# A change to a kernel

A Trainium2 kernel in Tile. Each change is traced through the code before it is run; then its result is given, and at the end why.

## The inputs

From the reference program:

~~~python
D_MODEL = 1024
BATCH = 1
SEQ = 512
DEPTH = 2
CHUNK = 64
Q_BLOCK = 128
HEAD_DIM = 128
N_MIX_HEADS = D_MODEL // HEAD_DIM
MIX_WIDTH = N_MIX_HEADS * HEAD_DIM
A_HEADS = N_MIX_HEADS // 2
B_HEADS = N_MIX_HEADS - A_HEADS
C_HEADS = N_MIX_HEADS // 2
D_HEADS = N_MIX_HEADS - C_HEADS
A_HALF = HEAD_DIM // 2
A_W = A_HEADS * HEAD_DIM
B_W = B_HEADS * HEAD_DIM
C_W = C_HEADS * HEAD_DIM
D_W = D_HEADS * HEAD_DIM
CONV_W = 4
ROPE_THETA = 10000.0
RMS_EPS = 1e-6
PLE_DIM = 256
N_GROUPS = 4
EXPERTS_PER_GROUP = 4
N_EXPERTS = N_GROUPS * EXPERTS_PER_GROUP
TOP_K_IN_GROUP = 2
EXPERT_FF = D_MODEL // 2
EVEN_SPLITS = (A_W, A_W, A_W, B_W, B_W, B_W, B_W, B_HEADS, B_HEADS)
ODD_SPLITS = (C_W, C_W, C_W, C_W, C_HEADS, C_HEADS, D_W, D_W, D_W, D_HEADS)
EVEN_IN = sum(EVEN_SPLITS)
ODD_IN = sum(ODD_SPLITS)
kernel_name = 'hybrid_chunk_causal_trunk'
_first_inputs = setup_inputs
_narrow_inputs = setup_inputs
~~~

The reference program's inputs, by name, type and shape:

~~~text
x: float32 [1, 512, 1024]
p: float32 [2, 1, 512, 256]
norm_mix: float32 [2, 1024]
norm_ffn: float32 [2, 1024]
norm_final: float32 [1024]
ab_w_in: float32 [1, 1024, 3592]
ab_w_out: float32 [1, 1024, 1024]
a_lam_q1: float32 [1, 64]
a_lam_k1: float32 [1, 64]
a_lam_q2: float32 [1, 64]
a_lam_k2: float32 [1, 64]
a_subln: float32 [1, 128]
b_conv: float32 [1, 4, 1024]
b_igate_bias: float32 [1, 4]
b_fgate_bias: float32 [1, 4]
b_norm: float32 [1, 128]
cd_w_in: float32 [1, 1024, 3596]
cd_w_out: float32 [1, 1024, 1024]
c_conv: float32 [1, 4, 1536]
c_a_log: float32 [1, 4]
c_dt_bias: float32 [1, 4]
c_norm: float32 [1, 128]
d_fgate_bias: float32 [1, 4]
moe_w_group: float32 [2, 1024, 4]
moe_b_group: float32 [2, 4]
moe_w_router: float32 [2, 1024, 16]
moe_b_router: float32 [2, 16]
moe_w_gate: float32 [2, 16, 1024, 512]
moe_w_up: float32 [2, 16, 1024, 512]
moe_w_down: float32 [2, 16, 512, 1024]
ple_w_gate: float32 [2, 1024, 1024]
ple_w_proj: float32 [2, 256, 1024]
~~~

## The kernel

This version passes the check below. Parts that the changes do not touch are left out, as marked.

~~~python
import math
from contextlib import ExitStack
import concourse.bass as bass
import concourse.tile as tile
from concourse import mybir
from concourse._compat import with_exitstack
F32 = mybir.dt.float32
F32R = mybir.dt.float32r
BF = mybir.dt.bfloat16
I32 = mybir.dt.int32
AF = mybir.ActivationFunctionType
OP = mybir.AluOpType
AX = mybir.AxisListType
S = 512
DM = 1024
T = 4
KD = 8
NH = 4
HD = 128
NE = 16
FF = 512
EPS = 1e-6
NEG = -1e30
NX = 7
C_ID, C_IOTA, C_I16, C_E128, C_ONE, C_PIDX, C_GLOB = 0, 128, 256, 272, 288, 289, 296
C_MT, C_CH, C_LT, C_SEL, C_LOAD = 296, 424, 552, 680, 392
C_MN, C_COS, C_SIN, C_EVEN = 688, 1200, 1712, 1536
C_BAND, C_MP, C_MS, C_ODD, C_END = 2224, 3120, 3248, 1152, 3376
P_SUB, P_BN, P_CN, P_CB, P_CC, P_GE, P_GO, P_RB, P_END = 0, 1, 2, 3, 35, 83, 86, 89, 91
LAST = 0
EARLY, AFTER = 4, 2
RINGS = (1, 1, 1, 1, 0, 0, 0, 2, 2, 2, 3, 2, 2)
HB, XB, YB, SB = 2, 2, 2, 2
RAW, SPLIT, LOW, MORE = 3, 4, 4, 5
AHEAD = (1, 1)
PRE = 2
RB = {"v": 4, "w": 8, "c0": 10, "c1": 10}
PB = {"m": 4, "w": 4}
ODD_ORDER = ["C0", "C1", "V", "D0", "C2", "D1", "C3", ("C0", "C1"), "D2", ("D0", "C2"), "D3", ("D1", "C3"), ("D2", "D3")]
EVEN_OUT = [(0, 1, 2, 3), (4, 5, 6, 7)]
def _head(name):
    return int(name[1]) + (NH if name[0] == "D" else 0)
def _outs(heads):
    return [("out", nh, heads[i], heads[i + 1]) for nh in range(2) for i in range(0, len(heads), 2)]
def _layer_units(layer):
    if layer == 0:
        u = [("T", 2, k) for k in range(4)] + [("gates", 0)]
        for n in range(NH):
# ... lines 49 to 52 left out
        for heads in EVEN_OUT:
            u += _outs(heads)
    else:
        u = [("gates", 1)]
        for o in ODD_ORDER:
            if o == "V":
                u += [("T", 8, k) for k in range(4)]
            elif isinstance(o, tuple):
                u += _outs([_head(n) for n in o])
            else:
                u += [("F", i, int(o[1])) for i in ((0, 1, 2, 3) if o[0] == "C" else (6, 7))]
    if len(u) % 2:
        u += [("pad",)]
    for e in range(NE + 1):
        u += [(m, e, k) if e < NE else ("pad",) for m in ("gate", "up") for k in range(4)]
        u += [("down", e - 1, k) if e else ("pad",) for k in range(4)]
    u += [("p", layer), ("pp", 0), ("pp", 1)]
    for nh in range(2):
        u += [("pg", nh, k) for k in range(4)]
    return u + [("pad",)]
UNITS = _layer_units(0) + _layer_units(1)
PADS = [0]
for c in range(len(UNITS) // 2):
    PADS.append(PADS[-1] + (UNITS[2 * c] == UNITS[2 * c + 1] == ("pad",)))
FIRST = [[i for i, u in enumerate(UNITS) if u == ("gate", 0, 0)][l] // 2 for l in range(2)]
@with_exitstack
def tile_hybrid_trunk(ctx, tc, x, wst, gains, small, lam, rwt, cst, out, stop=None):
    nc = tc.nc
    def pool_(name, bufs, **k):
        return tc.tile_pool(name=name, bufs=bufs, reuse_waits="tile", **k)
    const = ctx.enter_context(pool_("const", 1))
    st = ctx.enter_context(pool_("st", 2))
    dram = ctx.enter_context(tc.tile_pool(name="dram", bufs=1, space=bass.MemoryType.DRAM))
    mm = nc.tensor.matmul
# ... lines 87 to 91 left out
    h = const.tile([128, T, DM], F32, name="h")
    sm = const.tile([128, P_END], F32, name="sm")
    cs = const.tile([128, C_GLOB], F32, name="cs")
    ident = cs[:, C_ID:C_ID + 128]
    iota = cs[:, C_IOTA:C_IOTA + 128]
    epsc = const.tile([128, 1], F32, name="epsc")
    nc.vector.memset(epsc, EPS)
    onesb = const.tile([128, 128], BF, name="onesb")
    nc.vector.memset(onesb, 1.0)
    identb = const.tile([128, 128], BF, name="identb")
    maskc = const.tile([128, 128], BF, name="maskc")
    maskq = const.tile([128, 128], BF, name="maskq")
    ltri = const.tile([128, 128], BF, name="ltri")
    sel = const.tile([36, NH], F32R, name="sel")
    class W:
# ... lines 107 to 110 left out
        next = 0
        loaded = {}
        more = None
        rings = None
        base = 0
    rawp = ctx.enter_context(pool_("rawp", RAW))
    wp = ctx.enter_context(pool_("wp", SPLIT))
    gp = ctx.enter_context(pool_("gp", 1))
    xt = [None, None]
    def transposed(cx):
        xtp = cx.enter_context(pool_("xt", 1))
        xt[:] = [xtp.tile([128, KD, S], F32R, name="xt" + i) for i in "hl"]
    def banks(cx, **n):
        W.psum = cx.enter_context(pool_("psum", 1, space=bass.MemoryType.PSUM))
        W.banks = n
        W.ring = "w"
    def pm(shape):
        return W.psum.tile(shape, F32, name="m", bufs=W.banks["m"])
    def pw(shape):
        n = W.ring if W.ring in W.banks else "w"
        return W.psum.tile(shape, F32, name=n, bufs=W.banks[n])
    def gain_bc(i, eng=None):
        g = gp.tile([128, DM], F32, name="gbc")
        (eng or nc.sync).dma_start(out=g, in_=gains[i:i + 1, :].to_broadcast([128, DM]))
        return g
    def load(src, eng=None, pool=None, c=None):
        ring = pool or rawp
        if W.rings and not pool:
            ring = W.rings[RINGS[(c - W.base - PADS[c]) % len(RINGS)]]
        r = ring.tile([128, 2, 1024], F32, name="raw")
        (eng or nc.sync).dma_start(out=r, in_=src)
        return r
    def split(src, a=None):
        hi = wp.tile([128, 1024], F32R, name="whi")
        nc.scalar.copy(hi, src)
        lo = wp.tile([128, 1024], F32R, name="wlo")
        nc.vector.tensor_sub(lo, src, hi.bitcast(F32))
        if a:
            return (hi.rearrange("p (a b) -> p a b", a=a), lo.rearrange("p (a b) -> p a b", a=a))
        return hi, lo
    def ahead(eng=None, pool=None):
        c = W.next
        if 2 * c >= len(UNITS):
            return
        W.loaded[c] = load(wst[c], eng, pool, c)
        W.next += 1
    def load_x(t):
        nc.sync.dma_start(out=h[:, t, :], in_=x[t * 128:(t + 1) * 128, :])
    load_x(0)
    nc.sync.dma_start(out=cs, in_=cst[:, :C_GLOB])
    gain = gain_bc(0)
    ahead()
    for t in range(1, T):
        load_x(t)
    nc.sync.dma_start(out=sm, in_=small)
    nc.vector.tensor_copy(identb, ident)
    def unit(kind, a=None):
        while UNITS[W.pos][0] == "pad":
            W.pos += 1
        assert UNITS[W.pos][0] == kind, (UNITS[W.pos], kind)
        c, half = divmod(W.pos, 2)
        if c not in W.loaded:
            W.next = c
            ahead()
        W.pos += 1
        return split(W.loaded[c][:, half, :], a)
    def mm3(ps, l, r, start, stop):
        mm(ps, l[0], r[0], start=start, stop=False)
        mm(ps, l[0], r[1], start=False, stop=False)
        mm(ps, l[1], r[0], start=False, stop=stop)
    def norm_tile(t, gbc, xn):
        ss = st.tile([128, 2], F32, name="nss", bufs=4)
        act(xn, h[:, t, :], AF.Square, accum_out=ss[:, 0:1])
        act(ss[:, 1:2], ss[:, 0:1], AF.Ln, bias=epsc, scale=1.0 / DM)
        act(ss[:, 0:1], ss[:, 1:2], AF.Exp, scale=-0.5)
        stt(xn, h[:, t, :], ss[:, 0:1], gbc, op0=OP.mult, op1=OP.mult)
        return xn
    def to_T(src, t):
        for half in range(2):
            ps = pw([128, 4, 128])
            for d in range(4):
                k = 4 * half + d
                nc.tensor.transpose(ps[:, d, :], src[:, k * 128:(k + 1) * 128], ident)
            o = (slice(None), slice(4 * half, 4 * half + 4), slice(t * 128, (t + 1) * 128))
            nc.scalar.copy(xt[0][o], ps)
            last = nc.vector.tensor_sub(xt[1][o], ps, xt[0][o].bitcast(F32))
        return last
    def proj_f(w, parts=1):
        ps = pm([128, S])
        for i in range(parts):
            c = slice(i * S // parts, (i + 1) * S // parts)
            for k in range(KD):
                mm3(ps[:, c], (w[0][:, k, :], w[1][:, k, :]), (xt[0][:, k, c], xt[1][:, k, c]), k == 0, k == KD - 1)
        return ps
    def proj_t(emit):
        ps = [pm([128, 512]) for _ in range(T)]
        for i in range(4):
            w = unit("T", 2)
            for t in range(T):
                c = slice(t * 128, (t + 1) * 128)
                for j in range(2):
                    k = 2 * i + j
                    mm3(ps[t], (xt[0][:, k, c], xt[1][:, k, c]), (w[0][:, j, :], w[1][:, j, :]), k == 0, k == 7)
        for t in range(T):
            emit(t, ps[t])
    def values(v):
        def emit(t, ps):
            for n in range(NH):
                nc.scalar.copy(v[n][:, t, :HD], ps[:, n * 128:(n + 1) * 128])
        proj_t(emit)
    def conv_silu(tmp, ps, wcol, o, scale=1.0):
        acc = tmp()
        act(acc, ps, AF.Copy, scale=sm[:, wcol + 3:wcol + 4])
        for j in range(1, 4):
            stt(acc[:, j:], ps[:, :S - j], sm[:, wcol + 3 - j:wcol + 4 - j], acc[:, j:], op0=OP.mult, op1=OP.add)
        e = tmp()
        nc.gpsimd.tensor_scalar(e, acc, -80.0, None, op0=OP.max)
        act(e, e, AF.Exp, scale=-1.0)
        act(e, e, AF.Ln, bias=1.0)
        act(e, e, AF.Exp, scale=-1.0)
        stt(o, acc, scale, e, op0=OP.mult, op1=OP.mult)
    def rows_split(r, rows):
        nc.vector.memset(r.bitcast(F32), 0.0)
        nc.scalar.copy(r[0:4, :], rows)
        nc.vector.tensor_sub(r[32:36, :], rows, r[0:4, :].bitcast(F32))
    def bcast(rows, n):
        ps = pw([128, S])
        mm(ps, sel[:, n:n + 1].to_broadcast([36, 128]), rows, start=True, stop=True)
        return ps
    def log_sigmoid_rows(r4, ps, r0, bias):
        f, a = r4(), r4()
        ts(f, ps[r0:r0 + 4, :], bias, None, op0=OP.add)
        ts(a, f, -1.0, None, op0=OP.mult)
        tt(a, a, f, op=OP.max)
        act(a, a, AF.Exp, scale=-1.0)
        act(a, a, AF.Ln, bias=1.0)
        stt(f, f, 0.0, a, op0=OP.min, op1=OP.subtract)
        return f, a
    def cols_of(c, rows):
        ps = pw([128, T, NH])
        for t in range(T):
            nc.tensor.transpose(ps[:, t, :], rows[:, t * 128:(t + 1) * 128], ident[:4, :4])
        nc.vector.tensor_copy(c, ps)
    def mean_ln(tmp, src, scale):
        sq = tmp()
        act(sq, src, AF.Square)
        ps = pw([128, S])
        mm(ps, cs[:, C_ONE:C_ONE + 1].to_broadcast([128, 128]), sq, start=True, stop=True)
        l = tmp()
        act(l, ps, AF.Ln, bias=epsc, scale=scale)
        return l
    def out_proj(mix):
        m = len(mix)
        for nh in range(2):
            w = [unit("out", 2) for _ in range(m // 2)]
            for t in range(T):
                c = slice(t * 128, (t + 1) * 128)
                ps = pm([128, 512])
                for j in range(m):
                    x_, w_ = mix[j], w[j // 2]
                    mm3(ps, (x_[0][:, c], x_[1][:, c]), (w_[0][:, j % 2, :], w_[1][:, j % 2, :]), j == 0, j == m - 1)
                r = slice(nh * 512, (nh + 1) * 512)
                tt(h[:, t, r], h[:, t, r], ps, op=OP.add)
    def softmax_block(p, ps, n):
        nm = st.tile([128, 4], F32, name="nm", bufs=6)
        nc.vector.reduce_max(nm[:, 0:1], ps[:, :n], axis=AX.X)
        ts(nm[:, 1:2], nm[:, 0:1], -1.0, None, op0=OP.mult)
        act(p[:, :n], ps[:, :n], AF.Exp, bias=nm[:, 1:2], accum_out=nm[:, 2:3])
        nc.vector.reciprocal(nm[:, 3:4], nm[:, 2:3])
        return p, nm[:, 3:4]
    def put_T(wt, p, i):
        ps = pw([128, 4, 128])
        for j in range(i + 1):
            nc.tensor.transpose(ps[:, j, :], p[:, j * 128:(j + 1) * 128], ident)
        nc.scalar.copy(wt[:, :i + 1, i * 128:(i + 1) * 128], ps[:, :i + 1, :])
    def put_Tj(wt, p, i):
        ps = pw([128, 4, 128])
        for j in range(i + 1):
            nc.tensor.transpose(ps[:, j, :], p[:, j * 128:(j + 1) * 128], ident)
        for j in range(i + 1):
            nc.scalar.copy(wt[j][:, i * 128:(i + 1) * 128], ps[:, j, :])
    def pv(v, wt):
        o = pw([128, S])
        for j in range(T):
            w = wt[j] if isinstance(wt, list) else wt[:, j]
            mm(o[:, j * 128:], v[:, j, :HD], w[:, j * 128:], start=(j == 0), stop=(j == T - 1))
        return o
    yrow = dram.tile([(NE + NX) * 128, DM], F32, name="yrow")
    xrow = dram.tile([S, DM], F32, name="xrow")
    def norm_T(xn, g):
        for t in range(T):
            last = to_T(norm_tile(t, g, xn()), t)
        return last
    def masks(pool):
        c2 = pool.tile([128, C_LOAD], F32, name="c2", bufs=1)
        nc.sync.dma_start(out=c2, in_=cst[:, C_MT:C_MT + C_LOAD])
        nc.vector.tensor_copy(maskq, c2[:, 0:128])
        nc.vector.tensor_copy(maskc, c2[:, 128:256])
        nc.vector.tensor_copy(ltri, c2[:, 256:384])
        nc.vector.tensor_copy(sel, c2[:36, 384:384 + NH])
    def finish(pool, src, bufs=7):
        hi = pool.tile([128, S], F32R, name="mixh", bufs=bufs)
        lo = pool.tile([128, S], F32R, name="mixl", bufs=bufs)
        nc.scalar.copy(hi, src)
        nc.vector.tensor_sub(lo, src, hi.bitcast(F32))
        return hi, lo
    banks(ctx, m=4, w=4)
    def even_mixer():
        with ExitStack() as cx:
            transposed(cx)
            with pool_("np", 4) as np_:
                turned = norm_T(lambda: np_.tile([128, DM], F32, name="xn"), gain)
# ... lines 323 to 325 left out
            tmp = lambda: mp.tile([128, S], F32, name="tmp", bufs=8)
            ce = mp.tile([128, C_EVEN], F32, name="ce", bufs=1)
# ... lines 328 to 331 left out
            acol = mp.tile([128, T, NH], F32, name="acol", bufs=1)
            ecol = mp.tile([128, T, NH], F32, name="ecol", bufs=1)
            mrs = mp.tile([36, S], F32R, name="mrs", bufs=1)
            lmb = st.tile([128, 4], F32, name="lmb", bufs=1)
            sgain = st.tile([128, 1], F32, name="sgain", bufs=1)
            nlam = lmb[:, 2:3]
            lm = mp.tile([128, 4, 64], F32, name="lm", bufs=1)
            nc.sync.dma_start(out=lm, in_=lam[None].to_broadcast([128, 4, 64]))
            lmt = mp.tile([128, 2, 64], F32, name="lmt", bufs=1)
# ... lines 341 to 348 left out
            va = [mp.tile([128, T, HD + 1], F32, name="v", bufs=6) for _ in range(NH)]
# ... lines 350 to 372 left out
            def rotated():
                qk = mp.tile([128, 2, S], F32, name="qk")
                for i in range(2):
                    ps = proj_f(unit("F", 8))
                    act(qk[:, i, :], ps, AF.Copy, scale=0.125 if i == 0 else 1.0)
                sw = mp.tile([128, 2, S], F32, name="sw", bufs=1)
                for q in range(4):
                    nc.gpsimd.dma_start(out=sw[q * 32:(q + 1) * 32], in_=qk[(q ^ 1) * 32:(q ^ 1) * 32 + 32])
                nc.gpsimd.tensor_tensor(sw, sw, sinb, op=OP.mult)
                tt(qk, qk, cosb, op=OP.mult)
                tt(qk, qk, sw, op=OP.add)
                return qk
            qkn = rotated()
            for n in range(NH):
# ... lines 387 to 389 left out
                wt = mp.tile([128, 4, S], F32, name="wt", bufs=1)
                def logits(i):
                    nk = 128 * (i + 1)
                    pr = []
                    for m in range(2):
                        ps = pw([128, S])
                        r = slice(64 * m, 64 * m + 64)
                        mm(ps[:, :nk], qk[r, 0, i * 128:(i + 1) * 128], qk[r, 1, :nk], start=True, stop=False)
                        mm(ps[:, nk - 128:nk], identb, maskc, start=False, stop=True)
                        pr.append(softmax_block(tmp(), ps, nk))
                    return pr
                nxt = logits(0)
                for i in range(T):
# ... lines 403 to 406 left out
                    c1 = st.tile([128, 1], F32, name="c1", bufs=4)
# ... lines 408 to 416 left out
            vb = [mp.tile([128, T, HD + 1], F32, name="v", bufs=6) for _ in range(NH)]
# ... lines 418 to 420 left out
            og = mp.tile([128, T, 512], F32, name="og", bufs=1)
# ... lines 422 to 426 left out
            def convolved(n):
                qk = mp.tile([128, 2, S], F32, name="qk")
                q, k = qk[:, 0, :], qk[:, 1, :]
                conv_silu(tmp, proj_f(unit("F", 8)), P_CB + 4 * n, q)
                conv_silu(tmp, proj_f(unit("F", 8)), P_CB + 4 * (NH + n), k, HD ** -0.5)
                return q, k
            nxt = convolved(0)
            for n in range(NH):
# ... lines 435 to 440 left out
                at = mp.tile([128, 4, S], F32, name="wt", bufs=1)
# ... lines 442 to 453 left out
                dn = st.tile([128, 2, T], F32, name="dn")
# ... lines 455 to 474 left out
                hi = xp.tile([128, S], F32R, name="mixh", bufs=7)
                lo = xp.tile([128, S], F32R, name="mixl", bufs=7)
# ... lines 477 to 481 left out
    def odd_mixer():
        with ExitStack() as cx:
            xp = cx.enter_context(pool_("xp", 2))
            mp = cx.enter_context(pool_("mp", 2))
            tmp = lambda: mp.tile([128, S], F32, name=W.ring, bufs=RB[W.ring])
            co = mp.tile([128, C_ODD], F32, name="co", bufs=1)
# ... lines 488 to 494 left out
            bcol = mp.tile([128, T, NH], F32, name="bcol", bufs=1)
            betc = mp.tile([128, T, NH], F32, name="betc", bufs=1)
            ktc = mp.tile([128, T, NH], F32, name="ktc", bufs=1)
            brs = mp.tile([36, S], F32R, name="brs", bufs=1)
            crs = mp.tile([36, S], F32R, name="crs", bufs=1)
# ... lines 500 to 502 left out
            ea = st.tile([4, 1], F32, name="ea", bufs=1)
# ... lines 504 to 528 left out
            def mixer_c(o_, n):
# ... lines 530 to 541 left out
                dc = st.tile([128, 2, T], F32, name="dc")
# ... lines 543 to 584 left out
                for i in range(1, 7):
# ... lines 586 to 589 left out
                    if i < 6:
                        ps = pw([128, T, 128])
                        for c in range(T):
                            mm(ps[:, c, :], blk(tv, c), blk(xs, c), start=True, stop=True)
                        tt(q3(ti), q3(ti), ps, op=OP.add)
                        ps = pw([128, T, 128])
                        for c in range(T):
                            nc.tensor.transpose(ps[:, c, :], blk(ti, c), ident)
                        nc.scalar.copy(q3(tv), ps)
                    else:
                        ps = pw([128, T, 128])
                        for c in range(T):
                            mm(ps[:, c, :], blk(xs, c), blk(tv, c), start=True, stop=True)
                        tt(q3(tv), q3(tv), ps, op=OP.add)
                u, w, tb = tmp(), tmp(), tmp()
                tt(q3(tb), q3(tv), col(betc[:, :, n]), op=OP.mult)
                ps = pw([128, T, 128])
                for c in range(T):
                    mm(ps[:, c, :], blk(tb, c), blk(vt, c), start=True, stop=True)
                nc.scalar.copy(q3(u), ps)
                tt(q3(tv), q3(tv), col(ktc[:, :, n]), op=OP.mult)
                ps = pw([128, T, 128])
                for c in range(T):
                    mm(ps[:, c, :], blk(kt, c), blk(tv, c), start=True, stop=True)
                nc.scalar.copy(q3(w), ps)
                kd = tmp()
                tt(q3(kd), q3(kt), col(dc[:, 1, :]), op=OP.mult)
                o = pw([128, T, 128])
                sn = None
                for c in range(T):
                    if c:
                        ps = pw([128, 128])
                        mm(ps, blk(w, c), sn, start=True, stop=True)
                        tt(blk(u, c), blk(u, c), ps, op=OP.subtract)
                        mm(o[:, c, :], sn, blk(qd, c), start=True, stop=False)
                    mm(o[:, c, :], blk(u, c), blk(gt, c), start=(c == 0), stop=True)
                    if c < T - 1:
                        ps = pw([128, 128])
                        mm(ps, blk(kd, c), blk(u, c), start=True, stop=True)
                        s2 = mp.tile([128, 128], F32, name="state")
                        if c:
                            stt(s2, sn, dc[:, 0, c:c + 1], ps, op0=OP.mult, op1=OP.add)
                        else:
                            nc.vector.tensor_copy(s2, ps)
                        sn = s2
# ... lines 635 to 645 left out
            def mixer_d(o_, n, vd):
                q, k = tmp(), tmp()
                act(q, proj_f(unit("F", 8)), AF.Copy, scale=HD ** -0.5)
                nc.scalar.copy(k, proj_f(unit("F", 8)))
                wt = [tmp() for _ in range(T)]
                def logits(i):
                    nk = 128 * (i + 1)
                    ps = pw([128, S])
                    mm(ps[:, :nk], q[:, i * 128:nk], k[:, :nk], start=True, stop=False)
                    mm(ps[:, :nk], sel[:, n:n + 1].to_broadcast([36, 128]), crs[:, :nk], start=False, stop=False)
                    mm(ps[:, nk - 128:nk], identb, maskq, start=False, stop=True)
                    return ps
                ps = logits(0)
# ... lines 659 to 668 left out
            for o in ODD_ORDER:
# ... lines 670 to 673 left out
                elif isinstance(o, tuple):
                    out_proj([mix.pop(n) for n in o])
                elif o[0] == "C":
                    mixer_c(o, int(o[1]))
                else:
                    mixer_d(o, int(o[1]), vd)
    def moe(cx, low, layer):
        raw = gp.tile([128, KD, 20], F32, name="rw")
        nc.gpsimd.dma_start(out=raw, in_=rwt[layer])
        lowp = low.enter_context(pool_("low", LOW))
        late = low.enter_context(pool_("late", 1))
        kp_ = cx.enter_context(pool_("kp", 1, side="right"))
        W.more = cx.enter_context(pool_("more", MORE, side="right"))
        kx = low.enter_context(pool_("kx", 1, side="right"))
        cw = kp_.tile([128, 2, T], F32, name="cw")
        rowi = kp_.tile([128, 2, T], I32, name="rowi")
        exi = kp_.tile([1, 8], I32, name="exi")
        exf = kp_.tile([1, 8], F32, name="exf")
        toki = kp_.tile([128, NE], I32, name="toki")
        tokx = kp_.tile([128, NX], F32, name="tokx")
        tokn = kp_.tile([128, 1], I32, name="tokn")
        cnt = kp_.tile([128, 1], F32, name="cnt")
        slot = kp_.tile([128, 2, T], F32, name="slot")
        wx = kp_.tile([128, 2, 2, T, NX], BF, name="wx")
        W.rings = rawp, lowp, W.more, late
        W.base = FIRST[layer] - PADS[FIRST[layer]]
        stock = [c for c in range(FIRST[layer], FIRST[layer] + len(RINGS) + 6) if UNITS[2 * c] != ("pad",)][:len(RINGS)]
        def fetch(cs_, eng):
            for c in cs_:
                W.loaded[c] = load(wst[c], eng, c=c)
        fetch(stock[:EARLY], nc.gpsimd)
        eh = kx.tile([128, 2, KD, 128], F32R, name="eh")
        el = kx.tile([128, 2, KD, 128], F32R, name="el")
        def split_x(e, src):
            for half in range(2):
                ps = pw([128, 4, 128])
                for d in range(4):
                    k = 4 * half + d
                    nc.tensor.transpose(ps[:, d, :], src[:, k * 128:(k + 1) * 128], ident)
                o = (slice(None), e % 2, slice(4 * half, 4 * half + 4))
                W.turned = nc.scalar.copy(eh[o], ps)
                nc.vector.tensor_sub(el[o], ps, eh[o].bitcast(F32))
        def xpart(e, k):
            return eh[:, e % 2, k, :], el[:, e % 2, k, :]
        def gather(idx):
            xg = kx.tile([128, DM], F32, name="xg", bufs=XB)
            ins = nc.gpsimd.indirect_dma_start(out=xg, out_offset=None, in_=xrow,
                                               in_offset=bass.IndirectOffsetOnAxis(ap=idx, axis=0))
            return xg, ins
        def tokens(at, w, n, wh):
            tp = pw([128, n])
            tt(wh, iota[:, None, None, :].to_broadcast([128, 2, T, 128]),
               at[:, :, :, None].to_broadcast([128, 2, T, 128]), op=OP.is_equal)
            for t in range(T):
                for j in range(2):
                    for m in range(2):
                        mm(tp, wh[:, j, t, :], w[:, j, m, t, :], start=(t + j + m == 0), stop=(t == T - 1 and j + m == 2))
            return tp
        with ExitStack() as rx:
            ra = ExitStack()
            rp = ra.enter_context(pool_("ra", 1))
            fetch(stock[EARLY:len(RINGS) - AFTER], nc.sync)
            rw = rp.tile([128, KD, 40], F32R, name="rws")
            nc.scalar.copy(rw[:, :, 0:20], raw)
            nc.vector.tensor_sub(rw[:, :, 20:40], raw, rw[:, :, 0:20].bitcast(F32))
            g = gain_bc(2 * layer + 1)
            xns = []
            for i in range(2):
                pair = W.more.tile([128, 2, 1024], F32, name="raw")
                for t in range(2):
                    xns.append(norm_tile(2 * i + t, g, pair[:, t, :]))
            lp = pm([128, T, 40])
            rps = pm([40, S])
            rl = rp.tile([40, S], F32, name="rl")
            for i in range(2):
                for t in range(2):
                    nc.gpsimd.dma_start(out=xrow[(2 * i + t) * 128:(2 * i + t + 1) * 128, :], in_=xns[2 * i + t])
                    split_x(t, xns[2 * i + t])
                c = slice(i * 256, (i + 1) * 256)
                for k in range(KD):
                    for j in ((0, 1) if k == 0 else (1, 0)):
                        n = 20 if j else 40
                        mm(rps[:n, c], rw[:, k, :n], (eh, el)[j][:, :, k, :], start=(k == j == 0), stop=(k == KD - 1 and j == 0))
                ts(rl[:, c], rps[:, c], sm[:40, P_RB + layer:P_RB + layer + 1], None, op0=OP.add)
            fetch(stock[len(RINGS) - AFTER:len(RINGS) - LAST], nc.sync)
            for t in range(T):
                nc.tensor.transpose(lp[:, t, :], rl[:, t * 128:(t + 1) * 128], ident[:40, :40])
            ra.close()
            rp = rx.enter_context(pool_("ro", 1))
            lg = rp.tile([128, T, 20], F32, name="lg")
            nc.vector.tensor_copy(lg, lp[:, :, 0:20])
            tt(lg, lg, lp[:, :, 20:40], op=OP.add)
            i4 = cs[:, C_I16:C_I16 + 4][:, None, :]
            def first_max(v, n, name, one):
                m = rp.tile([128, n], F32, name=name + "m")
                nc.vector.reduce_max(m, v, axis=AX.X)
                b = lambda a: a[:, :, None].to_broadcast([128, n, 4])
                ii = i4.to_broadcast([128, n, 4])
                o = rp.tile([128, n, 4], F32, name=name + "o")
                tt(o, v, b(m), op=OP.is_equal)
                tt(o, o, ii, op=OP.mult)
                f = rp.tile([128, n], F32, name=name + "f")
                nc.vector.tensor_reduce(f, o, axis=AX.X, op=OP.min)
                tt(one, ii, b(f), op=OP.is_equal)
                return m
            oa = rp.tile([128, T, 5, 4], F32, name="oa")
# ... lines 780 to 782 left out
            ev = rp.tile([128, T, 4, 4], F32, name="ev")
            o2 = rp.tile([128, T, 4, 4], F32, name="o2")
# ... lines 785 to 788 left out
            ob = rp.tile([128, T, NE], BF, name="ob")
            ob4 = ob.rearrange("p t (g e) -> p t g e", g=4)
            os_ = rp.tile([128, T, 4, 4], F32, name="os")
            tt(os_, oa[:, :, 1:5, :], o2, op=OP.add)
            tt(ob4, os_, gb, op=OP.mult)
            o12 = rp.tile([128, 2, T, NE], F32, name="o12")
            for j, o in enumerate((oa[:, :, 1:5, :], o2)):
                tt(o12[:, j].rearrange("p t (g e) -> p t g e", g=4), o, gb, op=OP.mult)
            pp = pw([128, T + 1, NE])
            for t in range(T):
                for j in range(t):
                    mm(pp[:, t, :], onesb, ob[:, j, :], start=(j == 0), stop=False)
                mm(pp[:, t, :], ltri, ob[:, t, :], start=(t == 0), stop=True)
            for j in range(T):
                mm(pp[:, T, :], onesb, ob[:, j, :], start=(j == 0), stop=(j == T - 1))
            wb = rp.tile([128, 2, 2, T, NE], BF, name="wb")
            t128 = cs[:, C_E128:C_E128 + T][:, :, None]
# ... lines 806 to 809 left out
            om = rp.tile([128, 2, T, NE], F32, name="om", bufs=3)
            pos = rp.tile([128, 2, T], F32, name="pos")
            tt(om, o12, bj(pp[:, :T, :]), op=OP.mult)
            nc.vector.reduce_sum(pos, om, axis=AX.X)
            listed = nc.vector.tensor_copy(toki, tokens(pos, wb, NE, rp.tile([128, 2, T, 128], BF, name="wh")))
            (xg0, _), (xg1, second) = [gather(toki[:, e:e + 1]) for e in range(2)]
            xg = [xg0, xg1]
            with tc.issue_after(second.ins):
                fetch(stock[len(RINGS) - LAST:], nc.gpsimd)
            with tc.issue_after(W.turned.ins), tc.issue_after(listed.ins):
                pre = [unit("gate", 2) for _ in range(SPLIT)]
            split_x(0, xg0)
            tot = rp.tile([128, NE], F32, name="tot")
            nc.vector.tensor_copy(tot, pp[:, T, :])
            ext = rp.tile([128, 2, NE], F32, name="ext")
            ts(ext[:, 0, :], tot, 128.0, None, op0=OP.is_gt)
# ... lines 826 to 829 left out
            xe = rp.tile([1, 8, NE], F32, name="xe")
# ... lines 831 to 836 left out
            rb = rp.tile([128, NE], F32, name="rb")
            tt(rb, ext[:, 1, :], ext[:, 0, :], op=OP.subtract)
            ts(rb, rb, 128.0, -128.0, op0=OP.mult, op1=OP.add)
            sums = rp.tile([128, 2, 2, T], F32, name="sums")
            for i, a in enumerate((e128, rb)):
                om = rp.tile([128, 2, T, NE], F32, name="om", bufs=3)
                tt(om, o12, a[:, None, None, :].to_broadcast([128, 2, T, NE]), op=OP.mult)
                nc.vector.reduce_sum(sums[:, i], om, axis=AX.X)
            over = rp.tile([128, 2, T], F32, name="over")
            xloc = rp.tile([128, 2, T], F32, name="xloc")
            rowf = rp.tile([128, 2, T], F32, name="rowf")
# ... lines 848 to 851 left out
            tt(rowf, rowf, sums[:, 0], op=OP.add)
            nc.vector.tensor_copy(rowi, rowf)
            ts(xloc, over, 65536.0, -65536.0, op0=OP.mult, op1=OP.add)
            tt(xloc, xloc, sums[:, 1], op=OP.add)
            eqx = rp.tile([128, 2, T, NX], F32, name="eqx")
# ... lines 857 to 859 left out
            ge = rp.tile([128, 2, T, NX], F32, name="ge")
# ... lines 861 to 869 left out
            pt = rp.tile([128, T, 4], F32, name="pt")
            m12 = rp.tile([128, 2, T], F32, name="m12")
# ... lines 872 to 876 left out
            ptop = rp.tile([128, T], F32, name="ptop")
            nc.vector.reduce_sum(ptop, pt, axis=AX.X)
            nc.vector.reciprocal(ptop, ptop)
            ee = rp.tile([128, T], F32, name="ee")
            tt(ee, m12[:, 1], m12[:, 0], op=OP.subtract)
            act(ee, ee, AF.Exp)
            er = rp.tile([128, T], F32, name="er")
            ts(er, ee, 1.0, None, op0=OP.add)
            nc.vector.reciprocal(er, er)
            tt(cw[:, 0, :], er, ptop, op=OP.mult)
            tt(cw[:, 1, :], cw[:, 0, :], ee, op=OP.mult)
        with pool_("wk", 2) as wk:
            def swiglu(g, u):
                s = wk.tile([128, FF], F32, name="sg", bufs=SB)
                ts(s, g, -80.0, None, op0=OP.max)
                act(s, s, AF.Exp, scale=-1.0)
                act(s, s, AF.Ln, bias=1.0)
                act(s, s, AF.Exp, scale=-1.0)
                tt(s, s, g, op=OP.mult)
                tt(s, s, u, op=OP.mult)
                ps = pw([128, 4, 128])
                for f in range(4):
                    nc.tensor.transpose(ps[:, f, :], s[:, f * 128:(f + 1) * 128], ident)
                return ps
            def split_h(ps):
                hh = wk.tile([128, 4, 128], F32R, name="hh", bufs=HB)
                hl = wk.tile([128, 4, 128], F32R, name="hl", bufs=HB)
                nc.scalar.copy(hh, ps)
                nc.vector.tensor_sub(hl, ps, hh.bitcast(F32))
                return hh, hl
            hs = None
            for e in range(NE + 1):
                if e < NE:
                    if e + 2 < NE:
                        xg.append(gather(toki[:, e + 2:e + 3])[0])
                    gu = []
                    for m in ("gate", "up"):
                        ps = pm([128, FF])
                        for kp in range(4):
                            w = pre.pop(0) if pre else unit(m, 2)
                            for j in range(2):
                                k = 2 * kp + j
                                mm3(ps, xpart(e, k), (w[0][:, j, :], w[1][:, j, :]), k == 0, k == 7)
                        gu.append(ps)
                        if m == "gate" and e + 1 < NE:
                            split_x(e + 1, xg[e + 1])
                    if e == 0:
                        wh = wk.tile([128, FF], F32, name="sg", bufs=SB).bitcast(BF)
                        wh = wh.rearrange("p (a t b) -> p a t b", a=2, t=T)
                        nc.vector.tensor_copy(tokx, tokens(slot, wx, NX, wh))
                        nc.vector.tensor_copy(tokn, tokx[:, 0:1])
                        nc.vector.memset(cnt, 1.0)
                    with tc.high_priority(offset=40):
                        hh, hl = split_h(swiglu(*gu))
                last, hs = hs, (hh, hl)
                if e:
                    yp = [pm([128, 512]) for _ in range(2)]
                    for f in range(4):
                        w = unit("down")
                        for nh in range(2):
                            r = slice(nh * 512, (nh + 1) * 512)
                            mm3(yp[nh], (last[0][:, f, :], last[1][:, f, :]), (w[0][:, r], w[1][:, r]), f == 0, f == 3)
                    y = wk.tile([128, DM], F32, name="y", bufs=YB)
                    for nh in range(2):
                        nc.scalar.copy(y[:, nh * 512:(nh + 1) * 512], yp[nh])
                    put = nc.scalar.dma_start(out=yrow[(e - 1) * 128:e * 128, :], in_=y)
            ahead(pool=rawp)
            ahead(pool=W.more)
            pj = [W.more.tile([128, 2, 1024], F32, name="raw") for _ in range(2)]
            with tc.issue_after(put.ins):
                for _ in range(PRE):
                    ahead(nc.scalar, W.more)
            pe_ = unit("p", 2)
            w = [unit("pp", 2) for _ in range(2)]
            for t in range(T):
                c = slice(t * 128, (t + 1) * 128)
                for nh in range(2):
                    ps = pm([128, 512])
                    for j in range(2):
                        mm3(ps, (pe_[0][:, j, c], pe_[1][:, j, c]), (w[nh][0][:, j, :], w[nh][1][:, j, :]), j == 0, j == 1)
                    nc.scalar.copy(pj[t // 2][:, t % 2, nh * 512:(nh + 1) * 512], ps)
            with tc.issue_after(put.ins):
                nx = nc.values_load(exi[0:1, NX:NX + 1], min_val=0, max_val=NX,
                                    skip_runtime_bounds_check_because="1024 places fill at most 7 further blocks")
            with tc.If(nx > 0):
                with tc.For_i(0, nx, 1) as xi:
                    ex = nc.sync.value_load(exi[0:1, bass.ds(xi, 1)], min_val=0, max_val=NE - 1)
                    xgx, _ = gather(tokn)
                    eq = wk.tile([128, NX], F32, name="eq", bufs=1)
                    ef = wk.tile([128, 1], F32, name="ef", bufs=1)
                    stt(eq, cs[:, C_IOTA:C_IOTA + NX], cnt, tokx, op0=OP.is_equal, op1=OP.mult)
                    nc.vector.reduce_sum(ef, eq, axis=AX.X)
                    nc.vector.tensor_copy(tokn, ef)
                    ts(cnt, cnt, 1.0, None, op0=OP.add)
                    src = lambda c: wst[bass.ds(ex * 6 + (FIRST[layer] + c), 1)].rearrange("o p a b -> (o p) a b")
                    raw = {}
                    def part(c, i, a=None):
                        if c not in raw:
                            raw[c] = load(src(c), pool=rawp)
                        return split(raw[c][:, i, :], a)
                    split_x(0, xgx)
                    gu = []
                    for m in range(2):
                        ps = pm([128, FF])
                        for kp in range(4):
                            w = part(2 * m + kp // 2, kp % 2, 2)
                            for j in range(2):
                                k = 2 * kp + j
                                mm3(ps, xpart(0, k), (w[0][:, j, :], w[1][:, j, :]), k == 0, k == 7)
                        gu.append(ps)
                    hh, hl = split_h(swiglu(*gu))
                    yp = [pm([128, 512]) for _ in range(2)]
                    for f in range(4):
                        w = part(10 + f // 2, f % 2)
                        for nh in range(2):
                            r = slice(nh * 512, (nh + 1) * 512)
                            mm3(yp[nh], (hh[:, f, :], hl[:, f, :]), (w[0][:, r], w[1][:, r]), f == 0, f == 3)
                    y = wk.tile([128, DM], F32, name="y", bufs=YB)
                    for nh in range(2):
                        nc.scalar.copy(y[:, nh * 512:(nh + 1) * 512], yp[nh])
                    nc.sync.dma_start(out=yrow[bass.ds(xi * 128 + NE * 128, 128), :], in_=y)
        W.more = W.rings = None
        return cw, rowi, pj
    def ple(cx, layer, cw, rowi, pj):
        mp = cx.enter_context(pool_("pl", 1))
        for t in range(T):
            for j in range(2):
                yg = mp.tile([128, DM], F32, name="yg", bufs=5)
                last = nc.gpsimd.indirect_dma_start(
                    out=yg, out_offset=None, in_=yrow,
                    in_offset=bass.IndirectOffsetOnAxis(ap=rowi[:, j, t:t + 1], axis=0))
                stt(h[:, t, :], yg, cw[:, j, t:t + 1], h[:, t, :], op0=OP.mult, op1=OP.add)
            to_T(h[:, t, :], t)
        with tc.issue_after(last.ins):
            for _ in range(AHEAD[layer]):
                ahead(nc.gpsimd)
        for nh in range(2):
            w = [unit("pg", 2) for _ in range(4)]
            for t in range(T):
                ps = pm([128, 512])
                c = slice(t * 128, (t + 1) * 128)
                for k in range(KD):
                    wk = w[k // 2]
                    mm3(ps, (xt[0][:, k, c], xt[1][:, k, c]), (wk[0][:, k % 2, :], wk[1][:, k % 2, :]), k == 0, k == 7)
                s = mp.tile([128, 512], F32, name="sg", bufs=3)
                r = slice(nh * 512, (nh + 1) * 512)
                ts(s, ps, -80.0, None, op0=OP.max)
                act(s, s, AF.Exp, scale=-1.0)
                act(s, s, AF.Ln, bias=1.0)
                act(s, s, AF.Exp, scale=-1.0)
                tt(s, s, pj[t // 2][:, t % 2, r], op=OP.mult)
                tt(h[:, t, r], h[:, t, r], s, op=OP.add)
        with tc.issue_after(last.ins):
            g = gain_bc(2 * layer + 2, nc.gpsimd)
        xn = lambda: mp.tile([128, DM], F32, name="yg", bufs=5)
        if layer:
            for t in range(T):
                nc.sync.dma_start(out=out[t * 128:(t + 1) * 128, :], in_=norm_tile(t, g, xn()))
        else:
            norm_T(xn, g)
    def finish_h():
        for t in range(T):
            nc.sync.dma_start(out=out[t * 128:(t + 1) * 128, :], in_=h[:, t, :])
    def layer(i, cx):
        with ExitStack() as wx:
            with ExitStack() as low:
                r = moe(wx, low, i)
            transposed(cx)
            ple(wx, i, *r)
    even_mixer()
    if stop == "mix0":
        return finish_h()
    with ExitStack() as cx:
        layer(0, cx)
        if stop == "ple0":
            return finish_h()
        odd_mixer()
    if stop == "mix1":
        return finish_h()
    with ExitStack() as cx:
        layer(1, cx)
def _constants():
    import numpy as np
    c = np.zeros((128, C_END), np.float32)
    p = np.arange(128)[:, None]
# ... lines 1062 to 1087 left out
def _pack(i):
    import numpy as np
    f = {k: np.asarray(v) for k, v in i.items()}
    widths = {0: (512,) * 7 + (4, 4), 1: (512,) * 4 + (4, 4) + (512,) * 3 + (4,)}
    units = []
    for layer in range(2):
        w = f["ab_w_in"][0] if layer == 0 else f["cd_w_in"][0]
        wo = f["ab_w_out"][0] if layer == 0 else f["cd_w_out"][0]
        offs = np.concatenate([[0], np.cumsum(widths[layer])])
        kmaj = lambda a: a.reshape(a.shape[0] // 128, 128, a.shape[1]).transpose(1, 0, 2)
        for u in _layer_units(layer):
            o = np.zeros((128, 1024), np.float32)
            kind = u[0]
            if kind == "gates":
                g = np.zeros((DM, 128), np.float32)
                parts = [7, 8] if layer == 0 else [4, 5, 9]
                for j, s in enumerate(parts):
                    g[:, 32 * j:32 * j + 4] = w[:, offs[s]:offs[s] + 4]
                o = kmaj(g)
            elif kind == "T":
                o = kmaj(w[u[2] * 256:(u[2] + 1) * 256, offs[u[1]]:offs[u[1]] + 512])
            elif kind == "F":
# ... lines 1110 to 1148 left out
_NAMES = ["x", "wst", "gains", "small", "lam", "rwt", "cst"]
def kernel(**inputs):
# ... lines 1151 to 1158 left out
    for name in _NAMES:
        a = _np.ascontiguousarray(packed[name])
        arrays[f"in_{name}_dram"] = a
        args.append(nc.dram_tensor(f"in_{name}_dram", a.shape, _mybir.dt.from_np(a.dtype), kind="ExternalInput").ap())
    args.append(nc.dram_tensor("out_0_dram", (S, DM), F32, kind="ExternalOutput").ap())
# ... lines 1164 to 1168 left out
~~~

## The check

Each version is built for the chip and then run in the instruction-level simulator with its race detector on. The run must end, and the outputs must be finite and agree with the reference within bounds. A version can fail by a data race, a semaphore race, a deadlock, NaN or inf, wrong values, a read of memory that it has not written, or a refusal by the build. The simulator fills memory that was never written with NaN and refuses most reads of bytes that still belong to an earlier tile. Tile gives a tile its slot at its first write; tiles of one tag take their slots in the order in which the code first writes them, while other ready work may be reordered; a deadlock over slots is found when the kernel is built.

## Change 1, to the kernel above

~~~diff
--- before.py
+++ after.py
@@ -34,6 +34,8 @@
 RAW, SPLIT, LOW, MORE = 3, 4, 4, 5
 AHEAD = (1, 1)
 PRE = 2
+EG = 4
+DOWN = [(f, nh) for f in range(4) for nh in range(2)], [(f, nh) for nh in range(2) for f in range(4)]
 RB = {"v": 4, "w": 8, "c0": 10, "c1": 10}
 PB = {"m": 4, "w": 4}
 ODD_ORDER = ["C0", "C1", "V", "D0", "C2", "D1", "C3", ("C0", "C1"), "D2", ("D0", "C2"), "D3", ("D1", "C3"), ("D2", "D3")]
@@ -140,10 +142,10 @@
         r = ring.tile([128, 2, 1024], F32, name="raw")
         (eng or nc.sync).dma_start(out=r, in_=src)
         return r
-    def split(src, a=None):
-        hi = wp.tile([128, 1024], F32R, name="whi")
+    def split(src, a=None, pool=None):
+        hi = (pool or wp).tile([128, 1024], F32R, name="whi")
         nc.scalar.copy(hi, src)
-        lo = wp.tile([128, 1024], F32R, name="wlo")
+        lo = (pool or wp).tile([128, 1024], F32R, name="wlo")
         nc.vector.tensor_sub(lo, src, hi.bitcast(F32))
         if a:
             return (hi.rearrange("p (a b) -> p a b", a=a), lo.rearrange("p (a b) -> p a b", a=a))
@@ -164,7 +166,7 @@
         load_x(t)
     nc.sync.dma_start(out=sm, in_=small)
     nc.vector.tensor_copy(identb, ident)
-    def unit(kind, a=None):
+    def unit(kind, a=None, pool=None):
         while UNITS[W.pos][0] == "pad":
             W.pos += 1
         assert UNITS[W.pos][0] == kind, (UNITS[W.pos], kind)
@@ -173,7 +175,7 @@
             W.next = c
             ahead()
         W.pos += 1
-        return split(W.loaded[c][:, half, :], a)
+        return split(W.loaded[c][:, half, :], a, pool)
     def mm3(ps, l, r, start, stop):
         mm(ps, l[0], r[0], start=start, stop=False)
         mm(ps, l[0], r[1], start=False, stop=False)
@@ -684,7 +686,8 @@
         late = low.enter_context(pool_("late", 1))
         kp_ = cx.enter_context(pool_("kp", 1, side="right"))
         W.more = cx.enter_context(pool_("more", MORE, side="right"))
-        kx = low.enter_context(pool_("kx", 1, side="right"))
+        kc = cx.enter_context(ExitStack())
+        kx = kc.enter_context(pool_("kx", 1, side="right"))
         cw = kp_.tile([128, 2, T], F32, name="cw")
         rowi = kp_.tile([128, 2, T], I32, name="rowi")
         exi = kp_.tile([1, 8], I32, name="exi")
@@ -885,7 +888,8 @@
             nc.vector.reciprocal(er, er)
             tt(cw[:, 0, :], er, ptop, op=OP.mult)
             tt(cw[:, 1, :], cw[:, 0, :], ee, op=OP.mult)
-        with pool_("wk", 2) as wk:
+        if True:
+            wk = kc.enter_context(pool_("wk", 2, side="right"))
             def swiglu(g, u):
                 s = wk.tile([128, FF], F32, name="sg", bufs=SB)
                 ts(s, g, -80.0, None, op0=OP.max)
@@ -931,30 +935,42 @@
                 last, hs = hs, (hh, hl)
                 if e:
                     yp = [pm([128, 512]) for _ in range(2)]
-                    for f in range(4):
-                        w = unit("down")
-                        for nh in range(2):
-                            r = slice(nh * 512, (nh + 1) * 512)
-                            mm3(yp[nh], (last[0][:, f, :], last[1][:, f, :]), (w[0][:, r], w[1][:, r]), f == 0, f == 3)
+                    w = {}
+                    for f, nh in DOWN[e == NE]:
+                        if f not in w:
+                            w[f] = unit("down")
+                        r = slice(nh * 512, (nh + 1) * 512)
+                        mm3(yp[nh], (last[0][:, f, :], last[1][:, f, :]), (w[f][0][:, r], w[f][1][:, r]), f == 0, f == 3)
                     y = wk.tile([128, DM], F32, name="y", bufs=YB)
                     for nh in range(2):
-                        nc.scalar.copy(y[:, nh * 512:(nh + 1) * 512], yp[nh])
-                    put = nc.scalar.dma_start(out=yrow[(e - 1) * 128:e * 128, :], in_=y)
+                        r = slice(nh * 512, (nh + 1) * 512)
+                        nc.scalar.copy(y[:, r], yp[nh])
+                        if e == NE:
+                            put = nc.scalar.dma_start(out=yrow[(e - 1) * 128:e * 128, r], in_=y[:, r])
+                    if e < NE:
+                        nc.scalar.dma_start(out=yrow[(e - 1) * 128:e * 128, :], in_=y)
+            low.close()
+            pq = ExitStack()
+            wq = pq.enter_context(pool_("wq", 3))
             ahead(pool=rawp)
             ahead(pool=W.more)
             pj = [W.more.tile([128, 2, 1024], F32, name="raw") for _ in range(2)]
             with tc.issue_after(put.ins):
                 for _ in range(PRE):
                     ahead(nc.scalar, W.more)
-            pe_ = unit("p", 2)
-            w = [unit("pp", 2) for _ in range(2)]
-            for t in range(T):
-                c = slice(t * 128, (t + 1) * 128)
-                for nh in range(2):
+            pe_ = unit("p", 2, wq)
+            w = [unit("pp", 2, wq)]
+            with tc.issue_after(put.ins):
+                w.append(unit("pp", 2, wq))
+            pg = [unit("pg", 2) for _ in range(EG)]
+            for nh in range(2):
+                for t in range(T):
+                    c = slice(t * 128, (t + 1) * 128)
                     ps = pm([128, 512])
                     for j in range(2):
                         mm3(ps, (pe_[0][:, j, c], pe_[1][:, j, c]), (w[nh][0][:, j, :], w[nh][1][:, j, :]), j == 0, j == 1)
                     nc.scalar.copy(pj[t // 2][:, t % 2, nh * 512:(nh + 1) * 512], ps)
+            pq.close()
             with tc.issue_after(put.ins):
                 nx = nc.values_load(exi[0:1, NX:NX + 1], min_val=0, max_val=NX,
                                     skip_runtime_bounds_check_because="1024 places fill at most 7 further blocks")
@@ -995,9 +1011,10 @@
                     for nh in range(2):
                         nc.scalar.copy(y[:, nh * 512:(nh + 1) * 512], yp[nh])
                     nc.sync.dma_start(out=yrow[bass.ds(xi * 128 + NE * 128, 128), :], in_=y)
+        kc.close()
         W.more = W.rings = None
-        return cw, rowi, pj
-    def ple(cx, layer, cw, rowi, pj):
+        return cw, rowi, pj, pg
+    def ple(cx, layer, cw, rowi, pj, pg):
         mp = cx.enter_context(pool_("pl", 1))
         for t in range(T):
             for j in range(2):
@@ -1011,7 +1028,7 @@
             for _ in range(AHEAD[layer]):
                 ahead(nc.gpsimd)
         for nh in range(2):
-            w = [unit("pg", 2) for _ in range(4)]
+            w = [pg.pop(0) if pg else unit("pg", 2) for _ in range(4)]
             for t in range(T):
                 ps = pm([128, 512])
                 c = slice(t * 128, (t + 1) * 128)
~~~

### Trace

1. The diff, in order.
 - Constants: `EG = 4`, and `DOWN`, two orders over (f, nh).
 - `split` and `unit` take an optional `pool`; tags `whi` and `wlo`, by default in `wp`.
 - `kx` moves from `low` to a new stack `kc`, still on the right side.
 - `wk` moves from a left-side `with` to `kc`, right side.
 - The down projection walks `DOWN[e == NE]`, keeping units in a dict `w`. The last `y` goes out as two half-row DMAs; `put` is now set only at `e == NE`.
 - `low.close()` comes early, and a pool `wq` of 3 holds the splits of `p`, `pp`, `pp`.
 - `pg = [unit("pg", 2) for _ in range(EG)]` comes before the pj matmuls; the pj loops swap nh and t; `pq.close()` precedes the overflow block.
 - `kc.close()` ends `moe`; `pg` is returned and popped in `ple`.

2. Down order. For `e < NE`, `DOWN[0]` is f outer, nh inner, so `w[f]` is made at nh = 0 and used twice, the earlier sequence. At e = 16, `DOWN[1]` is nh outer: trips (0,0), (1,0), (2,0), (3,0) make four units, then (0,1) to (3,1) reuse them. All four are live at once, and `wp` has `SPLIT = 4` slots per tag. Is a fifth asked for before (0,1) runs? The next default-pool split is the first `pg`, coded after the loop, and its slot frees after the (0,1) matmuls, which need nothing from `pg`. Each `yp[nh]` starts at f = 0 and stops at f = 3 in its own PSUM tile. This closes.

3. The half-row DMAs. `nc.scalar.copy(y[:, r], yp[nh])` writes the half that `put` then sends to `yrow[1920:2048, r]`. The two destinations are disjoint columns. For `e < NE` the whole row block still goes out after both copies. The first read of `put` is after the loop, by which time e = 16 has set it. Closed.

4. Pool nesting. Right side: `kp_`, `more`, `kx`, `wk`; `kc.close()` pops `wk` then `kx`, leaving `more` for `pj`. Left side: `lowp`, `late`, with `ra` and `ro` opened and closed above them; with `wk` gone from the left, `low.close()` pops the top two. `wq` then opens and closes there. Later closing of an emptied `low` by `layer` is harmless. Is there room? `wk` changes side without growing. `wq` takes 3 × 8 KiB = 24 KiB where `lowp` and `late` gave back 4 × 8 + 8 = 40 KiB. Closed.

5. Who writes the raws that the early `pg` units read? From an even start the tail of a layer packs as (p, pp0), (pp1, pg0), (pg1, pg2), (pg3, pg4), and so on. The two `ahead` calls and `PRE = 2` more load exactly those four chunks, so `unit("pg", 2)` four times finds pg0 to pg3 already loaded. `W.more` holds 2 `pj` tiles plus 3 raws, which is `MORE = 5`. Closed.

6. The pj loops. With nh outer, each (t, nh) still starts a fresh `pm` tile and writes its own columns of `pj[t // 2][:, t % 2, ...]`: trip (nh 0, t 0) writes columns 0 to 511 of the first tile, and trip (1, 3) columns 512 to 1023 of the second. `wq` has 3 slots and exactly 3 units. The edge from `put` to the second `pp` split has `put` as an earlier ACT instruction that waits for earlier work such as the down matmuls and `y`. No cycle there.

7. Slots of `wp` from here on. `EG = 4` units go through `split(..., pool=None)`, so `(pool or wp).tile(..., name="whi")` is `wp`, and the same holds for `wlo`. The slots held are:
 - pg[0]: one `whi`, one `wlo`
 - pg[1], pg[2], pg[3]: likewise
 That is 4 of 4 in each tag. Their last readers are the matmuls in `ple`, after `w = [pg.pop(0) if pg else unit("pg", 2) for _ in range(4)]`.

8. What asks for `wp` between those writes and reads? The overflow block does: `w = part(2 * m + kp // 2, kp % 2, 2)` calls `return split(raw[c][:, i, :], a)`, with no pool given. At m = 0, kp = 0 the `nc.scalar.copy(hi, src)` is the fifth `whi` write after the last down unit. It needs the slot of pg[0].

9. Could a `ple` matmul release pg[0] before the block? Its other operand is `xt`, written by `to_T(h[:, t, :], t)`, and `h` takes `yg`, gathered by `indirect_dma_start(... in_=yrow ...)`. The block writes `yrow[bass.ds(xi * 128 + NE * 128, 128), :]`, at an offset known only at run time, so the gather follows the block. The language also schedules an `If` body as one unit that nothing outside interleaves with. So the body's split waits for pg[0]'s readers, and those readers wait for the body.

10. Does `nx == 0` avoid it? Slots are assigned when the kernel is built, and the body of `tc.If(nx > 0)` and its loop is traced whatever the input is. Could the pg splits be placed after the body instead? Tiles of one tag are first written in code order, and the four `pg` tiles are written before the body's. In the old code `wp` at this point held only `p` and the two `pp` units, whose readers all stood before the block, so the body could always obtain slots. Now no slot is free in either tag.

11. The remaining splits. In `ple` the second nh pass has `pg` empty and takes `unit("pg", 2)` four times; its slots free after the first pass's matmuls, which is fine by itself. The loads in the body go to `rawp`, whose readers are earlier splits, so they do not block. `split_x(0, xgx)` uses `eh`, `el`, and `kx` is still open. These close.

12. Weighing. Pools, space, loads, the pj order and the half-row DMAs hold. One fault stands: four `pg` splits fill all of `wp` across a block that must split through `wp`, while their readers depend on that block. It occurs in layer 0 on every schedule, and a deadlock over slots is found when the kernel is built. The forecast is a deadlock at the build.

Verdict before the run: it deadlocks (chance of passing: 5 in 100).

### Result

The version deadlocked.

~~~text
DeadlockException: Deadlock detected!
Tile whi_5623 (needed by I-5574, BassTileConditionalBlock from kernel.py::977) is waiting for a slot of tag 'whi' (without tag= or offset=, a tile's tag is its name) of pool 'wp' (bufs=4); all of that tag's slots are held by whi_5486, whi_5490, whi_5494, whi_5498.
If the tiles on a line above must be live at the same time, raise bufs= for their tag or give some of them another tag.
  line 1181, in kernel: with _tile.TileContext(nc) as tc:
~~~

## Trying a fix

Steps 7 to 10 found this fault: `whi_5623` is the first `split` of `part` inside the conditional block, and `whi_5486` to `whi_5498` are the four `pg` splits. The block needs slots whose readers do not wait for it; `wq`, already paid for, supplies three.

~~~diff
--- before.py
+++ after.py
@@ -971,5 +971,4 @@
                         mm3(ps, (pe_[0][:, j, c], pe_[1][:, j, c]), (w[nh][0][:, j, :], w[nh][1][:, j, :]), j == 0, j == 1)
                     nc.scalar.copy(pj[t // 2][:, t % 2, nh * 512:(nh + 1) * 512], ps)
-            pq.close()
             with tc.issue_after(put.ins):
                 nx = nc.values_load(exi[0:1, NX:NX + 1], min_val=0, max_val=NX,
@@ -990,5 +989,5 @@
                         if c not in raw:
                             raw[c] = load(src(c), pool=rawp)
-                        return split(raw[c][:, i, :], a)
+                        return split(raw[c][:, i, :], a, wq)
                     split_x(0, xgx)
                     gu = []
@@ -1012,4 +1011,5 @@
                         nc.scalar.copy(y[:, nh * 512:(nh + 1) * 512], yp[nh])
                     nc.sync.dma_start(out=yrow[bass.ds(xi * 128 + NE * 128, 128), :], in_=y)
+        pq.close()
         kc.close()
         W.more = W.rings = None
~~~

The slots of `wq` hold `p` and two `pp` splits, read last by the pj matmuls before the block; each body split then serves one or two `mm3` groups at a time, so three slots suffice. The pool's 24 KiB stay held through the block, under the 40 KiB that `lowp` and `late` held there before. `wq` is alone on the left above the older pools, so its later close keeps the order. A space or ordering fault after the deadlock remains possible. Chance of passing: 86 in 100.

The patched version passed the check.

The run confirms that the deadlock is gone with `EG = 4` and all four early `pg` splits kept; the patched version was not run on a chip. The patch cures the fault rather than quieting the check, since the body's splits no longer need `wp`. It gives up the early close of `wq`, whose 24 KiB now stay held through the block. The three hunks were tested only together.

## Why change 1 failed

The rule that decides the case comes from Tile's slot model and the message: a tile keeps its slot until its last reader, and an `If` is scheduled as one unit. So tiles that are written before a block, and whose readers depend on it, must leave free the slots that its body needs of the same tag and pool.

Before the change, the `p` and `pp` splits in `wp` were read before the block, and `ple` split its `pg` units after it.

On a chip. The build stops while the instructions are being ordered, so no program exists and nothing reaches a chip.

The trace in hindsight. Steps 7 to 10 decided it, and they hold. The message confirms the pool, tag, count and waiting block; it names no layer, so that the fault arises in layer 0 is likely from it, not shown. The patched version's pass supports the steps that closed the down order, the half-row DMAs, the loads and the loop swap, because it keeps all of them. It supports the pool nesting and the space total of step 4 with one difference, the later `pq.close()`. No deciding step rested on a left-out line.

To carry over. When tiles are written before a conditional block and read after it, check whether their readers depend on that block. If they do, the slots of their tag and pool that they leave free must cover what the block's own body needs of that tag.
